# Order of the projection units in the mixer's input phase: the sample tiles of the first two blocks and the first tiles of the blocks that follow

A Trainium2 kernel in raw Bass, reviewed for correctness before it was run.

## The reference

~~~python
import jax, jax.numpy as jnp
from jax import lax
import numpy as np
D_MODEL = 1024
BATCH = 1
SEQ = 1024
DEPTH = 2
DEC_BATCH = 8
DEC_SEQ = 4
PAST_LEN = 2048
PAGE_SIZE = 128
N_MIXERS = 4
GROUP_W = D_MODEL // N_MIXERS
HEAD_DIM = 64
N_HEADS = GROUP_W // HEAD_DIM
CONV_W = 3
DIL_PAIRS = ((128, 1), (512, 4), (2048, 16))
DIL_BLOCK = 128
MAX_WINDOW = 2048
DSA_TOPK = 256
DSA_QBLOCK = 128
IDX_HEADS = 4
IDX_DIM = 32
CHUNK = 128
GMLP_GROUPS = 4
ROPE_THETA = 500000.0
ROPE_FRAC = 4
D_FF = -(-8 * D_MODEL // (3 * 256)) * 256
EPS = 1e-6
SPLIT_SIZES = (GROUP_W,) * 9 + (IDX_HEADS * IDX_DIM, IDX_DIM, IDX_HEADS) + (GROUP_W,) * 2
PROJ_COLS = sum(SPLIT_SIZES)
ATTN_SCALE = HEAD_DIM ** -0.5
kernel_name = "hymba_conv_dilated_dsa_gmlp_step"
def rmsnorm(x, g):
    xf = x.astype(jnp.float32)
    y = xf * lax.rsqrt(jnp.mean(xf * xf, axis=-1, keepdims=True) + EPS)
    return (y * g.astype(jnp.float32)).astype(x.dtype)
def layernorm(x, g, b):
    xf = x.astype(jnp.float32)
    mu = jnp.mean(xf, axis=-1, keepdims=True)
    var = jnp.mean(jnp.square(xf - mu), axis=-1, keepdims=True)
    y = (xf - mu) * lax.rsqrt(var + EPS) * g.astype(jnp.float32) + b.astype(jnp.float32)
    return y.astype(x.dtype)
def rope(x, pos):
    rot = x.shape[-1] // ROPE_FRAC
    half = rot // 2
    inv = jnp.float32(ROPE_THETA) ** (-jnp.arange(half, dtype=jnp.float32) / half)
    ang = pos.astype(jnp.float32)[:, None] * inv[None, :]
    cos = jnp.cos(ang)[:, None, :]
    sin = jnp.sin(ang)[:, None, :]
    xf = x.astype(jnp.float32)
    x1, x2 = xf[..., :half], xf[..., half:rot]
    out = jnp.concatenate([x1 * cos - x2 * sin, x2 * cos + x1 * sin, xf[..., rot:]], axis=-1)
    return out.astype(x.dtype)
def split_proj(h, w_in):
    offs = np.cumsum(SPLIT_SIZES)[:-1].tolist()
    return jnp.split(h @ w_in, offs, axis=-1)
def heads(t):
    return t.reshape(t.shape[:-1] + (N_HEADS, HEAD_DIM))
def take_rows(a, idx):
    return jax.vmap(lambda ab, ib: ab[ib])(a, idx)
def conv3(ext, w):
    T = ext.shape[1] - (CONV_W - 1)
    return sum(w[i] * ext[:, i:i + T] for i in range(CONV_W))
def dilated_prompt(q, k, v, window, dil):
    B, S, H, Dh = q.shape
    span = window // dil
    unit = dil * DIL_BLOCK
    Lp = -(-S // unit) * unit
    nb = Lp // unit
    def classes(t):
        t = jnp.pad(t, ((0, 0), (0, Lp - S), (0, 0), (0, 0)))
        t = t.reshape(B, Lp // dil, dil, H, Dh).transpose(0, 2, 1, 3, 4)
        return t.reshape(B, dil, nb, DIL_BLOCK, H, Dh)
    def with_prev(t):
        prev = jnp.pad(t[:, :, :-1], ((0, 0), (0, 0), (1, 0), (0, 0), (0, 0), (0, 0)))
        return jnp.concatenate([prev, t], axis=3)
    qc = classes(q)
    kk = with_prev(classes(k))
    vv = with_prev(classes(v))
    s = jnp.einsum('brnqhd,brnkhd->brnhqk', qc, kk).astype(jnp.float32) * ATTN_SCALE
    i = jnp.arange(DIL_BLOCK)[:, None]
    j = jnp.arange(2 * DIL_BLOCK)[None, :]
    gap = DIL_BLOCK + i - j
    blk_ok = (jnp.arange(nb)[:, None, None] > 0) | (j[None] >= DIL_BLOCK)
    valid = (gap >= 0) & (gap <= span) & blk_ok
    s = jnp.where(valid[None, None, :, None], s, -jnp.inf)
    lse = jax.nn.logsumexp(s, axis=-1)
    p = jnp.exp(s - lse[..., None])
    o = jnp.einsum('brnhqk,brnkhd->brnqhd', p, vv.astype(jnp.float32))
    o = o.reshape(B, dil, Lp // dil, H, Dh).transpose(0, 2, 1, 3, 4).reshape(B, Lp, H, Dh)[:, :S]
    lse = lse.transpose(0, 1, 2, 4, 3).reshape(B, dil, Lp // dil, H)
    lse = lse.transpose(0, 2, 1, 3).reshape(B, Lp, H)[:, :S]
    return o, lse
def dilated_sample(q, k_ext, v_ext, window, dil):
    T = q.shape[1]
    wb = k_ext.shape[1] - T
    span = window // dil
    idx = wb + jnp.arange(T)[:, None] - dil * jnp.arange(span + 1)[None, :]
    valid = idx >= 0
    idxc = jnp.maximum(idx, 0)
    kg = k_ext[:, idxc]
    vg = v_ext[:, idxc]
    s = jnp.einsum('bthd,btjhd->bthj', q, kg).astype(jnp.float32) * ATTN_SCALE
    s = jnp.where(valid[None, :, None, :], s, -jnp.inf)
    lse = jax.nn.logsumexp(s, axis=-1)
    p = jnp.exp(s - lse[..., None])
    o = jnp.einsum('bthj,btjhd->bthd', p, vg.astype(jnp.float32))
    return o, lse
def merge_by_denominator(outs, lses):
    wts = jax.nn.softmax(jnp.stack(lses), axis=0)
    return jnp.sum(wts[..., None] * jnp.stack(outs), axis=0)
def indexer_scores(qi, wi, ki):
    sc = jax.nn.relu(jnp.einsum('bthd,bsd->bths', qi.astype(jnp.float32), ki.astype(jnp.float32)))
    return jnp.einsum('bth,bths->bts', wi.astype(jnp.float32), sc)
def attend_gathered(q, kg, vg, valid):
    s = jnp.einsum('bthd,btkhd->bthk', q, kg).astype(jnp.float32) * ATTN_SCALE
    s = jnp.where(valid[:, :, None, :], s, -jnp.inf)
    p = jax.nn.softmax(s, axis=-1)
    return jnp.einsum('bthk,btkhd->bthd', p.astype(vg.dtype), vg)
def dsa_prompt(q, k, v, qi, ki, wi):
    B, S = q.shape[:2]
    topk = min(DSA_TOPK, S // 4)
    nb = S // DSA_QBLOCK
    def blockify(t):
        return jnp.moveaxis(t.reshape((B, nb, DSA_QBLOCK) + t.shape[2:]), 1, 0)
    tpos = jnp.arange(S, dtype=jnp.int32).reshape(nb, DSA_QBLOCK)
    spos = jnp.arange(S, dtype=jnp.int32)
    def one_block(args):
        qb, qib, wib, tp = args
        I = indexer_scores(qib, wib, ki)
        I = jnp.where(spos[None, None, :] <= tp[None, :, None], I, -jnp.inf)
        _, idx = lax.top_k(I, topk)
        valid = idx <= tp[None, :, None]
        return attend_gathered(qb, take_rows(k, idx), take_rows(v, idx), valid)
    out = lax.map(one_block, (blockify(q), blockify(qi), blockify(wi), tpos))
    return jnp.moveaxis(out, 0, 1).reshape(B, S, N_HEADS, HEAD_DIM)
def dsa_sample(q, k_new, v_new, qi, ki_new, wi, ck, cv, cki, page_table):
    DB, T = q.shape[:2]
    page = ck.shape[1]
    P = page_table.shape[1] * page
    L = P + T
    topk = min(DSA_TOPK, L // 4)
    ki_past = cki[page_table].reshape(DB, P, IDX_DIM)
    ki_all = jnp.concatenate([ki_past, ki_new.astype(ki_past.dtype)], axis=1)
    tp = P + jnp.arange(T, dtype=jnp.int32)
    I = indexer_scores(qi, wi, ki_all)
    I = jnp.where(jnp.arange(L, dtype=jnp.int32)[None, None, :] <= tp[None, :, None], I, -jnp.inf)
    _, idx = lax.top_k(I, topk)
    valid = idx <= tp[None, :, None]
    in_past = idx < P
    pidx = jnp.minimum(idx, P - 1)
    phys = jnp.take_along_axis(page_table, (pidx // page).reshape(DB, -1), axis=1).reshape(idx.shape)
    off = pidx % page
    nidx = jnp.clip(idx - P, 0, T - 1)
    kg = jnp.where(in_past[..., None, None], ck[phys, off], take_rows(k_new, nidx).astype(ck.dtype))
    vg = jnp.where(in_past[..., None, None], cv[phys, off], take_rows(v_new, nidx).astype(cv.dtype))
    return attend_gathered(q, kg, vg, valid)
def spatial_gate(vn, w_s, b_s):
    B, S = vn.shape[:2]
    T = min(S, CHUNK)
    vc = vn.reshape(B, S // T, T, GMLP_GROUPS, GROUP_W // GMLP_GROUPS)
    wm = (w_s * jnp.tril(jnp.ones((CHUNK, CHUNK), w_s.dtype)))[:, :T, :T]
    s = jnp.einsum('gts,bnsgc->bntgc', wm, vc) + b_s[:, :T].T[None, None, :, :, None]
    return s.reshape(B, S, GROUP_W)
def mixer_prompt(h, w_in, conv_w, ln_g, ln_b, w_s, b_s):
    (a_h, a_b, a_c, b_q, b_k, b_v, c_q, c_k, c_v, c_qi, c_ki, c_wi, d_u, d_v) = split_proj(h, w_in)
    B, S = h.shape[:2]
    pos = jnp.arange(S, dtype=jnp.int32)
    u = a_c * a_h
    ext = jnp.pad(u, ((0, 0), (CONV_W - 1, 0), (0, 0)))
    out_a = a_b * conv3(ext, conv_w)
    st_a = ext[:, -(CONV_W - 1):]
    qb, kb, vb = rope(heads(b_q), pos), rope(heads(b_k), pos), heads(b_v)
    res = [dilated_prompt(qb, kb, vb, w, d) for (w, d) in DIL_PAIRS]
    out_b = merge_by_denominator([r[0] for r in res], [r[1] for r in res]).astype(h.dtype)
    nwin = min(MAX_WINDOW, S)
    qc, kc, vc = rope(heads(c_q), pos), rope(heads(c_k), pos), heads(c_v)
    qi = rope(c_qi.reshape(B, S, IDX_HEADS, IDX_DIM), pos)
    ki = rope(c_ki[:, :, None, :], pos)[:, :, 0]
    out_c = dsa_prompt(qc, kc, vc, qi, ki, c_wi)
    out_d = d_u * spatial_gate(layernorm(d_v, ln_g, ln_b), w_s, b_s)
    m = jnp.concatenate([out_a, out_b.reshape(B, S, GROUP_W), out_c.reshape(B, S, GROUP_W), out_d], axis=-1)
    return m, (st_a, kb[:, S - nwin:], vb[:, S - nwin:], kc, vc, ki)
def mixer_sample(h, conv_buf, kb_buf, vb_buf, ck, cv, cki, page_table, w_in, conv_w, ln_g, ln_b, w_s, b_s):
    (a_h, a_b, a_c, b_q, b_k, b_v, c_q, c_k, c_v, c_qi, c_ki, c_wi, d_u, d_v) = split_proj(h, w_in)
    DB, T = h.shape[:2]
    P = page_table.shape[1] * ck.shape[1]
    pos = P + jnp.arange(T, dtype=jnp.int32)
    u = a_c * a_h
    ext = jnp.concatenate([conv_buf.astype(u.dtype), u], axis=1)
    out_a = a_b * conv3(ext, conv_w)
    st_a = ext[:, -(CONV_W - 1):]
    qb, kb, vb = rope(heads(b_q), pos), rope(heads(b_k), pos), heads(b_v)
    k_ext = jnp.concatenate([kb_buf.astype(kb.dtype), kb], axis=1)
    v_ext = jnp.concatenate([vb_buf.astype(vb.dtype), vb], axis=1)
    res = [dilated_sample(qb, k_ext, v_ext, w, d) for (w, d) in DIL_PAIRS]
    out_b = merge_by_denominator([r[0] for r in res], [r[1] for r in res]).astype(h.dtype)
    qc, kc, vc = rope(heads(c_q), pos), rope(heads(c_k), pos), heads(c_v)
    qi = rope(c_qi.reshape(DB, T, IDX_HEADS, IDX_DIM), pos)
    ki = rope(c_ki[:, :, None, :], pos)[:, :, 0]
    out_c = dsa_sample(qc, kc, vc, qi, ki, c_wi, ck, cv, cki, page_table).astype(h.dtype)
    vn = layernorm(d_v, ln_g, ln_b)
    out_d = d_u * spatial_gate(vn, w_s, b_s)
    m = jnp.concatenate([out_a, out_b.reshape(DB, T, GROUP_W), out_c.reshape(DB, T, GROUP_W), out_d], axis=-1)
    return m, (st_a, kb, vb, kc, vc, ki, vn)
def finish(x, m, w_o, g_post_mix, g_pre_ffn, g_post_ffn, w_gate, w_up, w_down):
    x = x + rmsnorm(m @ w_o, g_post_mix)
    h = rmsnorm(x, g_pre_ffn)
    f = (jax.nn.silu(h @ w_gate) * (h @ w_up)) @ w_down
    return x + rmsnorm(f, g_post_ffn)
def setup_inputs(seed: int = 0) -> dict:
    key = jax.random.key(seed)
    ks = jax.random.split(key, 24)
    n_pages = PAST_LEN // PAGE_SIZE
    n_pool = (5 * DEC_BATCH * n_pages) // 4
    wb = min(MAX_WINDOW, PAST_LEN)
    def nrm(k, shape, s=1.0):
        return s * jax.random.normal(k, shape, jnp.float32)
    perm = jax.random.permutation(ks[8], n_pool)
    page_table = perm[:DEC_BATCH * n_pages].reshape(DEC_BATCH, n_pages).astype(jnp.int32)
    return {
        "x_prompt": nrm(ks[0], (BATCH, SEQ, D_MODEL)),
        "x_sample": nrm(ks[1], (DEC_BATCH, DEC_SEQ, D_MODEL)),
        "cache_conv_a": nrm(ks[2], (DEPTH, DEC_BATCH, CONV_W - 1, GROUP_W)),
        "cache_k_b": nrm(ks[3], (DEPTH, DEC_BATCH, wb, N_HEADS, HEAD_DIM)),
        "cache_v_b": nrm(ks[4], (DEPTH, DEC_BATCH, wb, N_HEADS, HEAD_DIM)),
        "cache_k_c": nrm(ks[5], (DEPTH, n_pool, PAGE_SIZE, N_HEADS, HEAD_DIM)),
        "cache_v_c": nrm(ks[6], (DEPTH, n_pool, PAGE_SIZE, N_HEADS, HEAD_DIM)),
        "cache_kidx_c": nrm(ks[7], (DEPTH, n_pool, PAGE_SIZE, IDX_DIM)),
        "page_table": page_table,
        "w_in": nrm(ks[9], (DEPTH, D_MODEL, PROJ_COLS), D_MODEL ** -0.5),
        "conv_w_a": nrm(ks[10], (DEPTH, CONV_W, GROUP_W), 0.5),
        "ln_g_d": 1.0 + nrm(ks[11], (DEPTH, GROUP_W), 0.05),
        "ln_b_d": nrm(ks[12], (DEPTH, GROUP_W), 0.02),
        "w_s_d": nrm(ks[13], (DEPTH, GMLP_GROUPS, CHUNK, CHUNK), CHUNK ** -0.5),
        "b_s_d": 1.0 + nrm(ks[14], (DEPTH, GMLP_GROUPS, CHUNK), 0.1),
        "w_o": nrm(ks[15], (DEPTH, D_MODEL, D_MODEL), D_MODEL ** -0.5),
        "w_gate": nrm(ks[16], (DEPTH, D_MODEL, D_FF), D_MODEL ** -0.5),
        "w_up": nrm(ks[17], (DEPTH, D_MODEL, D_FF), D_MODEL ** -0.5),
        "w_down": nrm(ks[18], (DEPTH, D_FF, D_MODEL), D_FF ** -0.5),
        "g_pre_mix": 1.0 + nrm(ks[19], (DEPTH, D_MODEL), 0.05),
        "g_post_mix": 1.0 + nrm(ks[20], (DEPTH, D_MODEL), 0.05),
        "g_pre_ffn": 1.0 + nrm(ks[21], (DEPTH, D_MODEL), 0.05),
        "g_post_ffn": 1.0 + nrm(ks[22], (DEPTH, D_MODEL), 0.05),
    }
def reference(x_prompt, x_sample, cache_conv_a, cache_k_b, cache_v_b, cache_k_c, cache_v_c, cache_kidx_c,
              page_table, w_in, conv_w_a, ln_g_d, ln_b_d, w_s_d, b_s_d, w_o, w_gate, w_up, w_down,
              g_pre_mix, g_post_mix, g_pre_ffn, g_post_ffn):
    xp, xs = x_prompt, x_sample
    p_states, s_states = [], []
    for l in range(DEPTH):
        mixw = (w_in[l], conv_w_a[l], ln_g_d[l], ln_b_d[l], w_s_d[l], b_s_d[l])
        ffw = (w_o[l], g_post_mix[l], g_pre_ffn[l], g_post_ffn[l], w_gate[l], w_up[l], w_down[l])
        mp, sp = mixer_prompt(rmsnorm(xp, g_pre_mix[l]), *mixw)
        xp = finish(xp, mp, *ffw)
        ms, ss = mixer_sample(rmsnorm(xs, g_pre_mix[l]), cache_conv_a[l], cache_k_b[l], cache_v_b[l],
                              cache_k_c[l], cache_v_c[l], cache_kidx_c[l], page_table, *mixw)
        xs = finish(xs, ms, *ffw)
        p_states.append(sp)
        s_states.append(ss)
    p_conv_a, p_k_b, p_v_b, p_k_c, p_v_c, p_kidx_c = [jnp.stack(t) for t in zip(*p_states)]
    s_conv_a, s_k_b, s_v_b, s_k_c, s_v_c, s_kidx_c, s_v_d = [jnp.stack(t) for t in zip(*s_states)]
    return (xp, xs, p_conv_a, p_k_b, p_v_b, p_k_c, p_v_c, p_kidx_c,
            s_conv_a, s_k_b, s_v_b, s_k_c, s_v_c, s_kidx_c, s_v_d)
_drawn_inputs = setup_inputs
def setup_inputs(seed=0):
    import zlib
    import numpy as np
    out = dict(_drawn_inputs(seed))
    spreads = {}
    factors = {'ln_b_d': 2.872}
    for name, (base, spread) in spreads.items():
        noise = np.random.default_rng([zlib.crc32(name.encode()), seed]).standard_normal(out[name].shape)
        drawn = base * np.exp(spread * noise) if base else spread * noise
        out[name] = __import__('jax').numpy.asarray(drawn.astype(out[name].dtype))
    for name, factor in factors.items():
        out[name] = (out[name] * factor).astype(out[name].dtype)
    return out
~~~

## The kernel before

This version passed the check below.

Parts that the change does not touch are left out, as marked.

~~~python
from contextlib import ExitStack, contextmanager
import numpy as np
import concourse.bass as bass
from concourse import mybir
ALU = mybir.AluOpType
ACT = mybir.ActivationFunctionType
AX = mybir.AxisListType
F32 = mybir.dt.float32
BF16 = mybir.dt.bfloat16
I32 = mybir.dt.int32
F32R = mybir.dt.float32r
P = 128
D = 1024
DEPTH = 2
SEQ = 1024
DB, DT = 8, 4
PAST = 2048
PAGE = 128
PAGES = PAST // PAGE
POOL_PAGES = 5 * DB * PAGES // 4
GW = 256
NH, HD = 4, 64
IXH, IXD = 4, 32
TOPK = 256
FF = 2816
EPS = 1e-6
SCALE = HD ** -0.5
THETA = 500000.0
NEG = -1e30
SLOTS = [7, 6, 3, 2, "s", 5, 4]
N_COUNTED = 4
MASKED = ["s", 7, 6, 5, 4, 3, 2]
KC = D // P
FC = FF // P
NS = DB * DT
TILES = SEQ // P + 1
PT = SEQ // P
T = SEQ + NS
TH = T // 3
NBANK = 8
C_AH, C_AB, C_AC, C_BQ, C_BK, C_BV, C_CQ, C_CK, C_CV = (i * GW for i in range(9))
C_IX = 9 * GW
IXW = IXH * IXD + IXD + IXH
C_DU = C_IX + IXW
C_DV = C_DU + GW
PROJ = C_DV + GW
FAR_TILES = (PAST - 512) // 16 * DT // P
NEAR_TILES = 512 // P
BT = FAR_TILES + NEAR_TILES
CT = PAGES
BLOCKS = [[(C_IX, IXW)], [(C_CV, GW)], [(C_CQ, GW)], [(C_CK, GW)], [(C_DV, GW)], [(C_AH, P), (C_AC, P)], [(C_AH + P, P), (C_AC + P, P)],
          [(C_BQ, GW)], [(C_BK, GW)], [(C_BV, GW)], [(C_AB, GW)], [(C_DU, GW)]]
KIN = PAST // 512 * DB * P
PAGES_AT = 170720
PAGE_SLOTS, PAGES_FIRST = 12, 6
EARLY_END = PAGES_AT + 4 * (KIN + 2 * KC * GW + P + NS + P + NS + 4 * len(SLOTS))
GAINS_AT = 228704
SBUF_END = 229344
FIRST_LEFT, NEXT_LEFT = 6 * P, 2 * TH
FIRST_GATHERS = 12
ROOT_AT = 224000
def tok(n):
    return P if n < PT else NS
def cols(n):
    return slice(n * P, n * P + tok(n))
# ... lines 66 to 70 left out
def constants():
# ... lines 72 to 90 left out
    out["own_col"] = np.tile((b[None, :] == np.arange(DB)[:, None]).astype(np.float32)[:, None, :],
                             (1, NH, 1)).reshape(1, DB * P).repeat(P, 0)
    out["rep_heads"] = np.tile(np.eye(NS, dtype=np.float32), (1, NH))
# ... lines 94 to 106 left out
    out["own_step"] = ((b[:, None] == b[None, :]) & (t[:, None] <= t[None, :])).astype(np.float32)
    pos = np.zeros((TILES, P), np.float32)
    pos[:PT] = np.arange(SEQ).reshape(PT, P)
    pos[PT, :NS] = PAST + t
    for name, half in (("rope_h", HD // 8), ("rope_i", IXD // 8)):
        inv = np.float32(THETA) ** (-np.arange(half, dtype=np.float32) / np.float32(half))
# ... lines 113 to 117 left out
CONST = constants()
# ... lines 119 to 122 left out
def program(nc, io):
    nc.disable_value_cache = True
    with ExitStack() as es:
# ... lines 126 to 128 left out
        def sb(name, shape, dt=F32, stack=es):
            return stack.enter_context(nc.sbuf_tensor(name + c.tag, shape, dt))
        def sem(name):
            s = es.enter_context(nc.semaphore(name))
# ... lines 133 to 146 left out
        def phase(hold=True):
            with ExitStack() as st:
                own = ExitStack()
                c.phase_sems = []
                c.layer_sem = lambda name: c.phase_sems.append(own.enter_context(nc.semaphore(name + c.tag))) or c.phase_sems[-1]
# ... lines 152 to 162 left out
        c.ps = es.enter_context(nc.psum_tensor("ps", [P, NBANK, 512], F32))
        c.xpark = nc.dram_tensor("xpark", (P, KC * T), F32, kind="Internal").ap()
        c.apark = nc.dram_tensor("apark", (P, FC * T), F32, kind="Internal").ap()
        c.ident = sb("ident", [P, P])
        c.ones = sb("ones", [P, P])
        c.eps = sb("eps", [P, 1])
        c.rope_h = sb("rope_h", [P, TILES, HD // 2])
        c.rope_i = sb("rope_i", [P, TILES, IXD // 2])
        c.page_rows, c.rows_next = sb("page_rows", [P, DB * PAGES // 4], I32), sb("rows_next", [P, DB * PAGES // 4], I32)
        c.x_at = nc.sbuf_base
# ... lines 173 to 193 left out
def load_x(c, st):
    nc, io, ps, xT, hT = c.nc, c.io, c.ps, c.xT, c.hT
    PIECES = ((0, 3), (3, 6), (6, TILES))
    at = lambda p_: slice(PIECES[p_][0] * P, min(PIECES[p_][1] * P, T))
    wide = lambda p_: at(p_).stop - at(p_).start
    xt = nc.alloc_sbuf_tensor_at("x_tok", [P, TILES, D], F32, offset=c.m_at)
    W_SQ = 4
    sb = lambda n, shape, dt=F32: c.sb(n, shape, dt, stack=st)
# ... lines 202 to 205 left out
    s = lambda n: c.layer_sem(f"x_{n}")
    x_in = [s(f"in{n}") for n in range(TILES)]
    ident_in, table_in, g_in, rope_in, ones_set, placed, spread, rows_set, turned, kept_1, kept_2, squared, summed, rooted, inverted, h_done = (
        s(n) for n in ("ident_in", "table_in", "g_in", "rope_in", "ones_set", "placed", "spread", "rows_set", "turned", "kept_1", "kept_2", "squared",
                       "summed", "rooted", "inverted", "h_done"))
    NB_TURN = 6
    with nc.Block() as block:
        @block.sync
        def _(sp):
            sp.dma_start(tables[:, :], io["page_table"].rearrange("b p -> (b p)").rearrange("(o n) -> o n", o=1)).then_inc(table_in, 16)
            sp.dma_start(page_step[:, :], io["page_step"]).then_inc(table_in, 16)
            sp.dma_start(c.ident[:, :], io["ident"]).then_inc(ident_in, 16)
            for n in range(TILES):
                src = io["x_prompt"][0, n * P:n * P + P, :] if n < PT else io["x_sample"].rearrange("b t d -> (b t) d")
                sp.dma_start(xt[:tok(n), n, :], src).then_inc(x_in[n], 16)
            sp.dma_start(g, gain(io["g_pre_mix"], 0)).then_inc(g_in, 16)
            load_columns(c, sp, 0, 0)
            load_columns(c, sp, 1, 0)
            load_index_constants(c, sp)
            sp.dma_start(c.rope_h[:, :, :], io["rope_h"].rearrange("p (n w) -> p n w", n=TILES)).then_inc(rope_in, 16)
            sp.dma_start(c.rope_i[:, :, :], io["rope_i"].rearrange("p (n w) -> p n w", n=TILES)).then_inc(rope_in, 16)
            for p_, (_, end) in enumerate(PIECES):
                sp.wait_ge(kept_1, end)
# ... lines 229 to 240 left out
        def _(pe):
            def turn(*tiles):
                for n in tiles:
                    m = tok(n)
                    pe.wait_ge(x_in[n], 16)
# ... lines 246 to 270 left out
        def _(act):
            def keep_first(n):
                act.wait_ge(turned, 2 * n + 1)
                act.activation(xT[:, 0:4, cols(n)], ps[:, 2 * n % NB_TURN, :].rearrange("p (k t) -> p k t", k=4)[:, :, 0:tok(n)],
                               ACT.Copy).then_inc(kept_1, 1)
            def keep(*tiles):
                for n in tiles:
                    act.wait_ge(turned, 2 * n + 2)
                    act.activation(xT[:, 4:8, cols(n)], ps[:, (2 * n + 1) % NB_TURN, :].rearrange("p (k t) -> p k t", k=4)[:, :, 0:tok(n)],
# ... lines 280 to 303 left out
        def _(dve):
            def keep(*tiles):
                for n in tiles:
                    dve.wait_ge(turned, 2 * n + 1)
                    dve.tensor_copy(xT[:, 0:4, cols(n)], ps[:, 2 * n % NB_TURN, :].rearrange("p (k t) -> p k t", k=4)[:, :, 0:tok(n)]).then_inc(kept_1, 1)
# ... lines 309 to 330 left out
def mixer_buffers(c, st):
# ... lines 332 to 336 left out
    c.acT = c.xT[:, 6:8, :]
    c.v = {"b": sb("v_b", [P, TILES, GW]), "c": sb("v_c", [P, TILES, GW])}
    c.chunk = {"b": 2, "c": 4}
    c.wi = sb("wi", [P, TILES, IXH])
    c.mask_c = sb("mask_c", [P, P * PT * (PT + 1) // 2], BF16)
    c.mask_s = sb("mask_s", [NS, PAST + NS], BF16)
    c.vn = sb("vn", [P, TILES, GW])
    c.ext_p = sb("ext_p", [P, 2, SEQ + 2])
    c.ext_s = sb("ext_s", [P, 2, DB, DT + 2])
# ... lines 346 to 390 left out
    late = c.xT[:, 4:8, :].rearrange("p k t -> p (k t)")
    rooms = [(late, 0, 2), (c.ext_p[:, :, :].rearrange("p k t -> p (k t)"), 0, 2), (c.vn[:, :, :].rearrange("p t n -> p (t n)"), 0, 2),
             (late, 2, 4), (c.ki_in[:, :, :, :].rearrange("p i b d -> p (i b d)"), 0, 4)]
    return [room[:, 1024 * i:1024 * i + 1024] for room, a, e in rooms for i in range(a, e)]
def gather_sample_page(c, pool, which, ci, b, slot):
    entry = b * (CT // 4) + ci
    pages = c.io[f"cache_{which}_c"].rearrange("l g (j c) h d -> (l g j) (c h d)", c=4)
    pool.indirect_dma_start(page_slots(c)[slot], None, pages,
                            bass.IndirectOffsetOnAxis(ap=c.page_rows[:, entry:entry + 1], axis=0)).then_inc(c.pages_in[slot], 16)
def mask_at(n):
    return slice(P * n * (n + 1) // 2, P * (n + 1) * (n + 2) // 2)
def mix_in(c, st):
    nc, io, ps, hT, l = c.nc, c.io, c.ps, c.hT, c.l
    sb = lambda name, shape, dt=F32: c.sb(name, shape, dt, stack=st)
    s = c.layer_sem
    W = c.W
    c.phase_sems.extend(c.early_sems)
    NSTAGE = 4
    stage = sb("stage", [P, NSTAGE, GW])
    part = sb("sample_part", [P, GW])
    r1, r2 = sb("rope_1", [P, 5, HD // 4]), sb("rope_2", [P, 5, HD // 4])
    st6, mv, ln_r = sb("ln_stats", [P, TILES, 6]), sb("ln_mv", [P, TILES, 2]), sb("ln_r", [P, TILES])
    NKS = PAST + NS
    score = {n: sb(f"score_{n}", [P, (n + 1) * P])[:, :] for n in range(TOPK // P, PT)}
    score["s"] = c.acT.rearrange("p k t -> p (k t)")[:NS, 0:NKS]
    junk = {x: c.mask_s[:, :] if x == "s" else c.mask_c[:, mask_at(x)] for x in score}
    causal, rep_heads, sum_heads, new_ok, bounds = c.causal, c.rep_heads, c.sum_heads, c.new_ok, c.bounds
    w_cols = sb("wi_col", [P, 1])
    late_v, late_e = c.vn[:, :, :].rearrange("p n t -> p (n t)"), c.ext_p[:, :, :].rearrange("p k t -> p (k t)")
    relu = late_v[:, 0:2048].rearrange("p (h t) -> p h t", h=IXH)
    ixz = late_v[:, 0:1024].rearrange("p (b t) -> p b t", b=DB)
    ixf, R = late_v[:, 1024:1152], late_v[:, 1152:1664]
    qi4 = c.acT.rearrange("p k t -> p (k t)")[:NS, 0:IXH * P].rearrange("p (h r d) -> p h r d", h=IXH, r=4)
    qi_tok = late_v[:NS, 2176:2304]
    ki4 = late_e[:, 0:NSTAGE * P].rearrange("p (e r d) -> p e r d", e=NSTAGE, r=4)
    ki_t = late_e[:, 0:1024].rearrange("p (b t) -> p b t", b=DB)
    own = late_e[:, 1024:2048].rearrange("p (b t) -> p b t", b=DB)
    late_k = c.ki_in[:, :, :, :].rearrange("p a b t -> p (a b t)")
    at_k = [0]
    def of_pages(rows, n):
        at_k[0] += n
        return late_k[:rows, at_k[0] - n:at_k[0]]
    equal = of_pages(P, NKS // 2).bitcast(BF16)
    ln_g, ln_b = of_pages(P, GW), of_pages(P, GW)
    cw = of_pages(P, 6).rearrange("p (k i) -> p k i", k=2)
    buf = of_pages(2 * DB, GW)
    NST = 2 + 2 * DB
    state, state_t = of_pages(P, 2 * NST).rearrange("p (k i) -> p k i", k=2), of_pages(NST, GW)
    ws, wT = (of_pages(P, 4 * P).rearrange("p (g t) -> p g t", g=4) for _ in range(2))
    w4 = of_pages(NS, 4 * NS).rearrange("p (g t) -> p g t", g=4)
    b_pair = of_pages(2, 4 * P).rearrange("p (k n t) -> p k n t", k=2, n=2)
    of_half = of_pages(2, P)
    tril, rep_step, own_step = of_pages(P, P), of_pages(DT, NS), of_pages(NS, NS)
    assert at_k[0] <= PAST // 512 * DB * P
    by_dve, by_act = SLOTS[:N_COUNTED], SLOTS[N_COUNTED:]
    ND, NSL = N_COUNTED, len(SLOTS)
    at = {x: slice(j, j + 1) for j, x in enumerate(SLOTS)}
    rows = {x: NS if x == "s" else P for x in SLOTS}
    count, sign, bound, exact = (sb(f"sel_{n}", [P, NSL]) for n in ("count", "sign", "bound", "exact"))
    prefix, cand, ok, low, high, flip = (sb(f"sel_{n}", [P, NSL], I32) for n in ("prefix", "cand", "ok", "low", "high", "flip"))
    rank_max = sb("rank_max", [P, NSL])
    w_in, ki_sem, in_, late_in = c.w_in, c.ki_sem, c.const_in, s("late_in")
    part_kept = s("part_kept")
    proj_done, freed_act, freed_dve = s("proj_done"), s("proj_freed_act"), s("proj_freed_dve")
    rope_1, rope_2, roped = s("rope_1"), s("rope_2"), s("roped")
    tp_done, tp_freed = s("tp_done"), s("tp_freed")
    staged_out = [s(f"staged_out{i}") for i in range(NSTAGE)]
    v_out = s("v_out")
    mv_set, mv_done, ln_rooted, ln_inv, ln_1, ln_2, ln_done, stats_done = (
        s(f"ln_{n}") for n in ("set", "mv", "rooted", "inv", "1", "2", "done", "stats_done"))
    heads_done, relud, relu_used = s("ix_heads"), s("ix_relu"), s("ix_relu_used")
    names = ("zeroed", "qi4", "ixq_turned", "ixf", "ixz", "w_col", "ki_turned", "ki_copied", "s_heads", "s_relu", "s_sum",
             "s_kept", "step", "cand", "counted", "ended", "unsigned", "sel", "united", "mask")
    q = {n: s(f"ix_{n}") for n in names}
    buf_turned, buf_set, ws_turned, ws_masked, w4_made, w4_masked, gated, gate_kept = (
        s(f"side_{n}") for n in ("buf_turned", "buf_set", "ws_turned", "ws_masked", "w4_made", "w4_masked", "gated", "gate_kept"))
    tap, state_set, state_turned, state_copied, state_out = (s(f"conv_{n}") for n in ("tap", "state_set", "state_turned", "state_copied", "state_out"))
    blocks = BLOCKS
    IX, CV, CQ, CK, DV, A0, A1, BQ, BK, BV, AB, DU = range(len(blocks))
    ROWS = (IX, CV, CQ, CK, DV, BQ, BK, BV)
    loads, at_w = [], [0, 0]
    for g, parts in enumerate(blocks):
        at_w[g % 2] += 16 * len(parts)
        loads.append(at_w[g % 2])
    T0, T1 = 5, 3
    units = [(g, n, 0) for g, tiles in ((IX, range(T0)), (CV, range(T1)), (IX, range(T0, TILES)), (CV, range(T1, TILES))) for n in tiles]
    for g in range(CQ, len(blocks)):
        units += [(g, n, 0) for n in range(TILES)] if g in ROWS else [(g, e, th) for e in range(2) for th in range(3)]
    NU = len(units)
    first = {g: min(i for i, u in enumerate(units) if u[0] == g) for g in range(len(blocks))}
    block_end = [max(i for i, u in enumerate(units) if u[0] == g) + 1 for g in range(len(blocks))]
    roping = [i for i, (g, n, _) in enumerate(units) if g in (IX, CQ, CK, BQ, BK)]
    rope_at = {i: r for r, i in enumerate(roping)}
    NTP = len(roping)
    TURN_LAG = 4
    chunks = [(n, a, min(512, (n + 1) * P - a)) for n in range(TOPK // P, PT) for a in range(0, (n + 1) * P, 512)]
    HC = PAST // 512
    NCONST, NLATE = 16 * 6, 16 * 12
    CHUNK_AT = T0 + T1
    SAMPLE_AT = CHUNK_AT + len(chunks)
    SPREAD_AT = SAMPLE_AT + HC + 3
    BITS = 31
    CONST_AT, LN_AT, TAP_AT, GATE_AT = first[A0], first[A0] + 1, first[BQ] + 1, first[BK]
    NGATE = PT // 2 + 1
    jobs = [("step", j) for j in range(BITS)] + [("end", 0)] + [("mask", j) for j in range(len(MASKED))]
    cost = {"step": lambda j: 5000, "end": lambda j: 8000, "mask": lambda j: 500 + 4.6 * (NKS if MASKED[j] == "s" else (MASKED[j] + 1) * P)}
    ends = [sum(cost[kind](j) for kind, j in jobs[:x + 1]) for x in range(len(jobs))]
    SLOT_TILES = range(TOPK // P, PT)
    due, done_by = -5000, {}
    for i in range(SPREAD_AT, NU):
        due += ((3500 if units[i][1] < PT else 1500) - (900 if i in rope_at else 0)) if units[i][0] in ROWS else 4300
        done_by[i] = sum(e <= due for e in ends)
    left = slice(NEXT_LEFT if l else FIRST_LEFT, T)
    wide = left.stop - left.start
    assert T0 * P <= FIRST_LEFT and T0 * P <= NEXT_LEFT
    NORM_AT = T0 - 1
    second = slice(3 * P, 6 * P)
    g_y, g_x, rstd_y, rstd_x = c.gains[:, 2, :], c.gains[:, 3, :], c.rstd_y[:, 0:wide], c.rstd_x[:, 0:wide]
    left_inv, left_scaled, left_x, left_sq, left_side, left_kept, left_sum, left_root, left_inv_x, left_h = (
        s(f"left_{n}") for n in ("inv", "scaled", "x", "sq", "side", "kept", "sum", "root", "inv_x", "h"))
    second_inv, second_h = s("second_inv"), s("second_h")
    bank = [i % 2 if i < SPREAD_AT else (0, 1, 5, 6, 7)[(i - SPREAD_AT) % 5] for i in range(NU)]
    turn_bank = [2 if i + TURN_LAG < SPREAD_AT or r % 2 else 4 for r, i in enumerate(roping)]
    turned_before = [max((x for x in range(r) if turn_bank[x] == turn_bank[r]), default=None) for r in range(NTP)]
    before = [max((j for j in range(i) if bank[j] == bank[i]), default=None) for i in range(NU)]
    of_dve = [g in (AB, DU) or g in (A0, A1) and n == 1 for g, n, _ in units]
    def parts_at(g):
        return T0 if g == IX else T1 if g == CV else 0
    def wait_freed(eng, i):
        eng.wait_ge(freed_dve if of_dve[i] else freed_act, sum(of_dve[j] == of_dve[i] for j in range(i + 1)))
    def staged(r, e):
        return sum(units[roping[x]][0] in (IX, CK, BK) for x in range(r) if x % NSTAGE == e)
    def kv_rows(name, n):
        if n < PT:
            return io["p_" + name][l][0].rearrange("s h d -> s (h d)")[n * P:(n + 1) * P]
        return io["s_" + name][l].rearrange("b t h d -> (b t) (h d)")
    def kidx_rows(n):
        return io["p_kidx_c"][l][0][n * P:(n + 1) * P] if n < PT else io["s_kidx_c"][l].rearrange("b t d -> (b t) d")
    with nc.Block() as block:
        @block.sync
        def _(sp):
            sp.dma_start(late_e[:, 1024:2048], io["own_col"]).then_inc(in_, 16)
            if l:
                sp.wait_ge(left_x, KC)
                sp.dma_start(c.xpark.rearrange("p (k t) -> p k t", k=KC)[:, :, left], c.xT[:, :, left]).then_inc(c.x_last_parked, 16)
            nv = 0
            for i, (g, n, _) in enumerate(units):
                m = tok(n)
                if g in (CV, BV):
                    wait_freed(sp, i)
                    sp.dma_start(kv_rows("v_c" if g == CV else "v_b", n), c.v["c" if g == CV else "b"][:m, n, :]).then_inc(v_out, 16)
                    nv += 1
                if i in rope_at:
                    r = rope_at[i]
                    sp.wait_ge(roped, r + 1)
                    if g == IX:
                        sp.dma_start(kidx_rows(n), stage[:m, r % NSTAGE, 4 * IXD:5 * IXD]).then_inc(staged_out[r % NSTAGE], 16)
                    elif g in (CK, BK):
                        sp.dma_start(kv_rows("k_c" if g == CK else "k_b", n), stage[:m, r % NSTAGE, :]).then_inc(staged_out[r % NSTAGE], 16)
                if i + 1 == block_end[g] and g + 2 < len(blocks):
                    sp.wait_ge(proj_done, i + 1)
                    load_columns(c, sp, g + 2, l)
                if i == SPREAD_AT:
                    sp.wait_ge(q["ki_turned"], HC)
                    sp.dma_start(ln_g, io["ln_g_d"][l].rearrange("(o n) -> o n", o=1).to_broadcast([P, GW])).then_inc(late_in, 16)
                    sp.dma_start(ln_b, io["ln_b_d"][l].rearrange("(o n) -> o n", o=1).to_broadcast([P, GW])).then_inc(late_in, 16)
                    for k in range(2):
                        sp.dma_start(cw[:, k, :], io["conv_w_a"][l].rearrange("i (k p) -> p k i", p=P)[:, k, :]).then_inc(late_in, 16)
                    sp.dma_start(buf, io["cache_conv_a"][l].rearrange("b i n -> (b i) n")).then_inc(late_in, 16)
                    sp.dma_start(ws, io["w_s_d"][l].rearrange("g t s -> t g s")).then_inc(late_in, 16)
                    for n_ in range(2):
                        sp.dma_start(b_pair[:, :, n_, :], io["b_s_d"][l].rearrange("(k e) t -> e k t", k=2)).then_inc(late_in, 16)
                    sp.dma_start(of_half, io["of_half"]).then_inc(late_in, 16)
# ... lines 564 to 566 left out
                if i == first[BV]:
                    sp.wait_ge(ln_done, TILES)
                    sp.dma_start(io["s_v_d"][l].rearrange("b t n -> (b t) n"), c.vn[:NS, PT, :]).then_inc(v_out, 16)
                    nv += 1
                    sp.wait_ge(state_copied, 1)
# ... lines 572 to 580 left out
        def _(pe):
            def project(i):
                g, n, th = units[i]
                if i == 0 or units[i - 1][0] != g:
                    pe.wait_ge(w_in[g % 2], loads[g])
                if before[i] is not None:
                    wait_freed(pe, before[i])
                if l == 0 and i == 3:
                    pe.wait_ge(second_h, KC)
                if i >= T0 + T1:
                    pe.wait_ge(left_h, KC)
                if g in ROWS:
                    m, w = tok(n), sum(x for _, x in blocks[g])
                    if n == parts_at(g):
                        for k in range(KC):
                            pe.matmul(ps[k % 4 * NS:k % 4 * NS + NS, bank[i], GW:GW + w], hT[:, k, cols(PT)], W[:, g % 2, k, 0:w],
                                            start=(k < 4), stop=(k >= 4), skip_group_check=True)
                    if n == PT:
                        pe.wait_ge(in_, NCONST)
                        pe.wait_ge(part_kept, ROWS.index(g) + 1)
                        pe.matmul(ps[:m, bank[i], 0:w], sum_heads[:, :], part[:, 0:w], start=True, stop=True).then_inc(proj_done, 1)
                        return
# ... lines 603 to 609 left out
            def turn(r):
                g, n, _ = units[roping[r]]
                m = tok(n)
                pe.wait_ge(roped, r + 1)
                if turned_before[r] is not None:
                    pe.wait_ge(tp_freed, turned_before[r] + 1)
                if g == IX:
                    srcs = [stage[:m, r % NSTAGE, 0:P], ki4[:m, r % NSTAGE, :, :].rearrange("p r d -> p (r d)")]
                else:
# ... lines 619 to 631 left out
            def turn_queries():
# ... lines 633 to 635 left out
                pe.wait_ge(in_, NCONST)
                pe.matmul(ps[:, 3, P:P + IXH], rep_heads[:, :], c.wi[:NS, PT, :], start=True, stop=True).then_inc(q["ixq_turned"], 1)
            def turn_pages(ch):
                if ch == 0:
# ... lines 640 to 682 left out
            def gate(x):
                if x:
                    pe.wait_ge(gate_kept, x)
                else:
                    pe.wait_ge(w4_masked, 4)
                    pe.wait_ge(state_copied, 1)
                tiles = range(2 * x, min(2 * x + 2, TILES))
                for k in range(2):
                    if tiles[0] < PT:
                        out, bias = ps[:, 3, k * 2 * P:(k + 1) * 2 * P], b_pair[:, k, :, :].rearrange("p n t -> p (n t)")
                    else:
                        out = ps[:, 3, k * 2 * P:k * 2 * P + NS].rearrange("p (b t) -> p b t", b=DB)
                        bias = b_pair[:, k, 0, 0:DT].unsqueeze(1).to_broadcast([2, DB, DT])
                    pe.matmul(out, of_half, bias, start=(k == 0), stop=False, skip_group_check=True)
                for j, n in enumerate(tiles):
                    m = tok(n)
                    pe.wait_ge(ln_done, n + 1)
                    for g in range(4):
                        out = ps[64 * (g % 2):64 * (g % 2) + 64, 3, g // 2 * 2 * P + j * P:g // 2 * 2 * P + j * P + m]
                        ins = pe.matmul(out, c.vn[:m, n, g * 64:(g + 1) * 64], wT[:, g, :] if n < PT else w4[:, g, :],
                                        start=False, stop=True, skip_group_check=True)
                ins.then_inc(gated, 1)
# ... lines 705 to 745 left out
        def _(act):
            def unload(i):
                g, n, th = units[i]
                act.wait_ge(proj_done, i + 1)
                if g in ROWS:
                    m = tok(n)
                    if n == parts_at(g):
# ... lines 753 to 755 left out
                    if i in rope_at:
                        r = rope_at[i]
                        if r >= NSTAGE:
                            act.wait_ge(tp_done, r - NSTAGE + 1)
                            if staged(r, r % NSTAGE):
                                act.wait_ge(staged_out[r % NSTAGE], 16 * staged(r, r % NSTAGE))
                        w = IXW if g == IX else GW
                        dst = stage[:m, r % NSTAGE, 0:w]
                    else:
                        w = GW
                        dst = c.vn[:m, n, :] if g == DV else c.v["c" if g == CV else "b"][:m, n, :]
                    act.activation(dst, src[:, 0:w], ACT.Copy).then_inc(freed_act, 1)
                    return
# ... lines 769 to 802 left out
            def unturn(r):
                g, n, _ = units[roping[r]]
                m, x = tok(n), "c" if g in (CQ, CK) else "b"
                act.wait_ge(tp_done, r + 1)
                dst = c.mT[:, c.chunk[x]:c.chunk[x] + 2, cols(n)] if g in (CQ, BQ) else c.kT[x][:, :, cols(n)]
                act.activation(dst, ps[:, turn_bank[r], 0:2 * P].rearrange("p (q t) -> p q t", q=2)[:, :, 0:m], ACT.Copy).then_inc(tp_freed, 1)
            def keep_index(r):
                n = units[roping[r]][1]
                m = tok(n)
                act.wait_ge(tp_done, r + 1)
                if n == 0:
                    act.wait_ge(c.x_parked, 32)
                if n == T0:
                    act.wait_ge(c.x_last_parked, 16)
                act.activation(c.qiT[:, cols(n)], ps[:, 2, 0:m], ACT.Copy)
                act.activation(c.kiT[:, cols(n)], ps[:, 2, P:P + m], ACT.Copy).then_inc(tp_freed, 1)
            def keep_gate(x):
                act.wait_ge(gated, x + 1)
                m = 2 * P if 2 * x + 1 < TILES else NS
                act.activation(c.mT[:, 6:8, 2 * x * P:2 * x * P + m], ps[:, 3, :].rearrange("p (k t) -> p k t", k=2)[:, :, 0:m],
                               ACT.Copy).then_inc(gate_kept, 1)
# ... lines 824 to 842 left out
            for i in range(NU):
                if i - TURN_LAG in rope_at and units[i - TURN_LAG][0] == IX:
                    keep_index(rope_at[i - TURN_LAG])
                elif i - TURN_LAG in rope_at:
# ... lines 847 to 861 left out
                if i == LN_AT:
                    act.wait_ge(mv_done, TILES)
                    act.activation(ln_r[:, :], mv[:, :, 1], ACT.Sqrt, bias=c.eps[:, 0:1]).then_inc(ln_rooted, 1)
                if 0 <= i - GATE_AT < NGATE:
# ... lines 866 to 874 left out
        def _(pool):
# ... lines 876 to 880 left out
            pool.wait_ge(late_in, NLATE)
            for n in range(TILES):
                m = tok(n)
                pool.tensor_scalar(c.vn[:m, n, :], c.vn[:m, n, :], mv[:m, n, 0:1], ln_r[:m, n:n + 1],
                                   ALU.subtract, ALU.mult).then_inc(ln_1, 1)
            for n in range(TILES):
                m = tok(n)
                pool.wait_ge(ln_1, n + 1)
                pool.tensor_tensor(c.vn[:m, n, :], c.vn[:m, n, :], ln_g[:m], ALU.mult).then_inc(ln_2, 1)
            for n in range(TILES):
                m = tok(n)
                pool.wait_ge(ln_2, n + 1)
# ... lines 893 to 907 left out
        def _(dve):
# ... lines 909 to 914 left out
            def rotate(i):
                g, n, _ = units[i]
                r = rope_at[i]
                m, e = tok(n), rope_at[i] % NSTAGE
                H, w, tab = (5, IXD, c.rope_i) if g == IX else (4, HD, c.rope_h)
                rot = w // 4
                half = rot // 2
# ... lines 922 to 932 left out
                last = dve.tensor_tensor(x[:, :, 0:rot], r1[:m, 0:H, 0:rot], r2[:m, 0:H, 0:rot], ALU.add)
                if g == IX:
                    last.then_inc(rope_2, 1)
                    dve.wait_ge(rope_2, r + 1)
                    if r >= NSTAGE:
                        dve.wait_ge(tp_done, r - NSTAGE + 1)
                    dve.tensor_copy(ki4[:m, r % NSTAGE, :, :], stage[:m, e, 4 * IXD:5 * IXD].unsqueeze(1).to_broadcast([m, 4, IXD]))
                    if n == PT:
                        dve.tensor_copy(qi_tok, stage[:m, e, 0:IXH * IXD])
                    last = dve.tensor_copy(c.wi[:m, n, :], stage[:m, e, 5 * IXD:IXW])
                last.then_inc(roped, 1)
            def index_scores(k):
                n, a, w = chunks[k]
                I = score[n]
# ... lines 947 to 957 left out
            def repeat_queries():
                dve.wait_ge(roped, TILES)
                dve.wait_ge(c.x_parked, 32)
                dve.wait_ge(c.x_last_parked, 16)
# ... lines 962 to 1089 left out
            def multiply(i):
                g, e, th = units[i]
                a, b = th * TH, (th + 1) * TH
                dve.wait_ge(proj_done, i + 1)
# ... lines 1094 to 1149 left out
            for i in range(NU):
                g, n, th = units[i]
                if i in rope_at:
                    rotate(i)
# ... lines 1154 to 1197 left out
def attend(c, st):
# ... lines 1199 to 1214 left out
    S = sb("scores", [P, 2, 2, SEQ])
    PTs = sb("probs_t", [P, 2, PT, P])
    rep, inv_cols = sb("inv_rows", [P, 2, 2, HD]), sb("inv_cols", [P, 2, P])
    mx, nmx, sm = sb("row_max", [P, 2, 2, 2]), sb("row_min", [P, 2, 2]), sb("row_sum", [P, 2, 2])
# ... lines 1219 to 1221 left out
    order = "cb"
    jobs = [(x, n, p) for x in order for n in reversed(range(PT)) for p in range(2)]
    J = len(jobs)
    pieces = [(j, a, min(512, (n + 1) * P - a)) for j, (x, n, p) in enumerate(jobs) for a in range(0, (n + 1) * P, 512)]
# ... lines 1226 to 1228 left out
    O_BANK, K_BANK, S_BANK = 4, 5, 7
    s_bank = lambda i: 2 if i in (1, 3) else 0
    s_before = lambda i: max((x for x in range(i) if s_bank(x) == s_bank(i)), default=None)
    NFIRST = 4
    V_BANK, G_BANK = {"c": S_BANK, "b": K_BANK + 1}, {"c": K_BANK, "b": S_BANK}
    tiles = {"b": BT, "c": CT}
    QB = 4
    qz = {x: of_h(2, DB, 32) for x in "bc"}
    SS = {x: of_h(tiles[x] * P + NS) for x in "bc"}
# ... lines 1238 to 1243 left out
    NSLOT = len(slots)
    chunks = {"b": [(0, FAR_TILES), (FAR_TILES, NEAR_TILES)], "c": [(4 * i, 4) for i in range(CT // 4)]}
    kitems = [(x, ci, a, nt, b) for x in order for ci, (a, nt) in enumerate(chunks[x]) for b in range(DB)]
    NK = len(kitems)
    items = [("k", *it) for it in kitems] + [("v", *it) for it in kitems]
    NQ = NK // QB
    NQ_C = len(chunks["c"]) * DB // QB
# ... lines 1251 to 1281 left out
    ALL_SCORES = 2 * NQ + 2
    def half(i, hf):
        nt = kitems[i][3]
        return 2 * hf, min(2, nt - 2 * hf)
    pgroups = [(x, a, min(4, tiles[x] - a)) for x in order for a in range(0, tiles[x], 4)]
    pgroups = [g for g in pgroups if g[0] == "c"] + [("c", CT, 0)] + [g for g in pgroups if g[0] == "b"] + [("b", BT, 0)]
    NPC = sum(g[0] == "c" for g in pgroups)
    LOAD, STRETCH = 2.3, 1.9
# ... lines 1290 to 1357 left out
    with nc.Block() as block:
# ... lines 1359 to 1384 left out
        def _(pe):
# ... lines 1386 to 1474 left out
            def value_group(g):
                x, ci, a, nt, b0 = kitems[QB * g]
                u = b0 // QB
                if g in (0, NQ_C):
# ... lines 1479 to 1481 left out
                    for h in range(2):
                        pe.matmul(ps[:, V_BANK[x], h * GW:(h + 1) * GW], PSs[x][:NS, tiles[x], :], c.v[x][:NS, PT, :],
                                  start=(h == 0), stop=False, skip_group_check=True)
                for j in range(QB):
# ... lines 1486 to 1593 left out
        def _(dve):
            spills = [0]
            def bias_scores(i):
                j, a, w = pieces[i]
                x, n, p = jobs[j]
                N = (n + 1) * P
# ... lines 1600 to 1640 left out
            def soft(x):
                xi, N = order.index(x), tiles[x] * P
                dve.wait_ge(q["qk"], ALL_SCORES if x == "b" else scores_done(NQ_C - 1, 1) + 1)
                spills[0] += 1
# ... lines 1645 to 1729 left out
def channel(c, st):
# ... lines 1731 to 1752 left out
    RING_AT = PAGES_AT - 512
# ... lines 1754 to 1760 left out
    HT = T // 2
    QT = HT // 2
    HK = KC // 2
# ... lines 1764 to 1770 left out
    x_comb = place("x_comb", c.x_at, [P, KC, T], F32R)
    K1, K2, T1, T2 = slice(0, HK), slice(HK, KC), slice(0, HT), slice(HT, T)
    comb_hi["s7"], comb_raw["s7"], comb_lo["s7"] = x_comb[:, K1, T1], xT[:, K2, T1], x_comb[:, K2, T1]
    comb_hi["s6"], comb_raw["s6"], comb_lo["s6"] = x_comb[:, K2, T2], xT[:, K1, T2], x_comb[:, K1, T2]
    A11, A12, A21, A22 = xT[:, K1, T1], xT[:, K2, T1], xT[:, K1, T2], xT[:, K2, T2]
    combs = {"s5": (A11, A12, ALU.add), "s1": (A11, A22, ALU.add), "s2": (A21, A22, ALU.add), "s7": (A12, A22, ALU.subtract),
             "s6": (A21, A11, ALU.subtract)}
    comb_nth = {n: i + 1 for i, n in enumerate(combs)}
    operand = [(act_hi[:, K1, T1], act_lo[:, K1, T1]), (act_hi[:, K2, T2], act_lo[:, K2, T2])] + \
              [(comb_hi[n], comb_lo[n]) for n in ("s1", "s5", "s2", "s7", "s6")]
    def hole(name, base, k):
# ... lines 1782 to 1785 left out
    NT = 4
# ... lines 1787 to 1792 left out
    PAIRS = (FC - 2) // 2
    NQ = 2 * PAIRS
    NP = 7 * NQ
# ... lines 1796 to 1800 left out
    S, R, PB, V = half(0), half(2), half(4), half(6)
# ... lines 1802 to 1806 left out
    BY_DVE = 7
    summed_by = [sum(len(weight(x)) > 1 for x in range(m + 1)) for m in range(NP)]
    order = [0, 1] + [f_of(pair, i) for pair in range(PAIRS) for i in range(2)]
    NX = 12
    x_ring = place("a_in", RING_AT, [P, NX, TH])
    NEAR = 16
# ... lines 1813 to 1817 left out
    GROUPS = ((0, 8), (8, 14), (14, 22))
# ... lines 1819 to 1826 left out
    NU = 3 * KC
    group_of = [next(g for g, (a, b) in enumerate(GROUPS) if a <= i < b) for i in range(FC)]
    assert HI0B_AT + 7168 <= GAINS_AT and rest + 4 * FC * TH <= over and at_scr + 640 + 4096 <= GAINS_AT
    NYT, EARLY_Y = 8, 10
    yt = place("y_tok", PAGES_AT, [P, NYT, 512])
    assert 2048 * NYT <= 16 * T
    y_halves = [(n, half_) for n in range(5) for half_ in range(2)] + [(n, half_) for half_ in range(2) for n in range(5, TILES)]
    NYH = len(y_halves)
    y_ready = [KC * ((n * P + tok(n) - 1) // TH) + 4 * half_ + 4 for n, half_ in y_halves]
# ... lines 1836 to 1839 left out
    NPRE = 4
# ... lines 1841 to 1847 left out
    UPS = [n for n in range(len(seq)) if up(n)]
# ... lines 1849 to 1884 left out
    with nc.Block() as block:
        @block.sync
        def _(sp):
# ... lines 1888 to 1899 left out
            def park_pair(pair, which):
                sp.wait_ge(a_mul, 4 * pair + which + 1)
                tile, i, t = ((a12, 1, T1), (a21, 0, T2), (t1[1], 0, T1), (t3[1], 1, T2))[which]
                sp.dma_start(apark[:, f_of(pair, i), t], tile[:, :]).then_inc(a_out[which], 16)
            def load_a(x):
# ... lines 1905 to 1980 left out
            def store_y(i):
                (n, half_), m = y_halves[i], tok(y_halves[i][0])
                w = slice(512 * half_, 512 * half_ + 512)
                sp.wait_ge(y_kept_dve if y_by_dve[i] else y_kept_act, y_nth[i])
                dst = io["y_prompt"][0, n * P:n * P + m, w] if n < PT else io["y_sample"].rearrange("b t d -> (b t) d")[:, w]
                sp.dma_start(dst, yt[:m, i % NYT, :]).then_inc(y_out[i % NYT], 16)
            x1_at = (3, 9, 17)
# ... lines 1988 to 2739 left out
_INS = ["x_prompt", "x_sample", "cache_conv_a", "cache_k_b", "cache_v_b", "cache_k_c", "cache_v_c", "cache_kidx_c", "page_table",
        "w_in", "conv_w_a", "ln_g_d", "ln_b_d", "w_s_d", "b_s_d", "w_o", "w_gate", "w_up", "w_down",
        "g_pre_mix", "g_post_mix", "g_pre_ffn", "g_post_ffn"]
_OUTS = [("y_prompt", (1, SEQ, D)), ("y_sample", (DB, DT, D)), ("p_conv_a", (DEPTH, 1, 2, GW)),
# ... lines 2744 to 2748 left out
def build(nc, shapes):
    io = {n: nc.dram_tensor(f"in_{n}", sh, dt, kind="ExternalInput").ap() for n, (sh, dt) in shapes.items()}
    for n, sh in _OUTS:
        io[n] = nc.dram_tensor(f"out_{n}", sh, F32, kind="ExternalOutput").ap()
# ... lines 2753 to 2763 left out
~~~

## The change

The change rearranges the early projection schedule in `mix_in`. The short sample tile (`PT`) of the index block and of the `CV` block no longer runs directly after its own block's last prompt tile. One full-size unit of the next block (`CV` tile 3, then `CQ` tile 0) is issued first, so the tensor engine has dense work before each sample tile. All other positions and the total number of units stay as they were, and every derived table (`first`, `block_end`, `roping`, `bank`, `before`) is recomputed from `units`.

~~~diff
--- before.py
+++ after.py
@@ -472,11 +472,12 @@
     for g, parts in enumerate(blocks):
         at_w[g % 2] += 16 * len(parts)
         loads.append(at_w[g % 2])
     T0, T1 = 5, 3
-    units = [(g, n, 0) for g, tiles in ((IX, range(T0)), (CV, range(T1)), (IX, range(T0, TILES)), (CV, range(T1, TILES))) for n in tiles]
+    units = [(g, n, 0) for g, tiles in ((IX, range(T0)), (CV, range(T1)), (IX, range(T0, PT)), (CV, (T1,)), (IX, (PT,)), (CV, range(T1 + 1, PT)),
+                                                 (CQ, (0,)), (CV, (PT,))) for n in tiles]
     for g in range(CQ, len(blocks)):
-        units += [(g, n, 0) for n in range(TILES)] if g in ROWS else [(g, e, th) for e in range(2) for th in range(3)]
+        units += [(g, n, 0) for n in range(g == CQ, TILES)] if g in ROWS else [(g, e, th) for e in range(2) for th in range(3)]
     NU = len(units)
     first = {g: min(i for i, u in enumerate(units) if u[0] == g) for g in range(len(blocks))}
     block_end = [max(i for i, u in enumerate(units) if u[0] == g) + 1 for g in range(len(blocks))]
     roping = [i for i, (g, n, _) in enumerate(units) if g in (IX, CQ, CK, BQ, BK)]
~~~

## The check

The check is the build for the chip, then a run in the instruction-level simulator with its race detector on. The run must end, and the outputs must be finite and agree with the reference within bounds. The ways it can end:

A. it passes
B. a data race: two accesses to the same memory (SBUF, PSUM or DRAM) that nothing orders, a PSUM bank conflict among them
C. a semaphore race: a wait that different increments can meet, or an increment or clear that is not ordered with a wait and can change what the wait sees
D. deadlock or hang: instructions wait on each other for ever, whether the build finds the cycle, the simulator stops, or the run times out
E. NaN or inf turns up in an output or on the way
F. wrong values: finite, but they differ from the reference by more than the check allows
G. a read of memory that was never written or still holds another tile's data, or an access out of bounds
H. the build refuses the kernel: no space, an operand or instruction that the hardware rules do not allow, or a check of the builder such as low-precision accumulation
I. the chip stops the program with an error

## The review, before the run

**New order.** IX 0–4 are units 0–4, CV 0–2 are 5–7, IX 5–7 are 8–10, and CV 3 is 11. IX 8 is 12, CV 4–7 are 13–16, CQ 0 is 17, CV 8 is 18, and CQ 1–8 are 19–26. `range(g == CQ, TILES)` starts CQ at 1, so no unit is lost or doubled and NU is unchanged.

**Weights: safe.** `block_end[IX]` becomes 13 and `block_end[CV]` 19. CQ is loaded into slot 0 after `proj_done` 13, and CK into slot 1 after 19. Each change of block re-waits `pe.wait_ge(w_in[g % 2], loads[g])`. The returns to CV at 18 and CQ at 19 wait for values already reached or on their way.

**Banks: safe.** `bank` and `before` are computed from position. Unit 12 waits for unit 10 to be freed and unit 18 for unit 16. Every unit up to 18 is unloaded by ACT, so the `freed_act` counts match.

**Roping, stage slots and turns: safe.** The rank order is unchanged: IX 8 is still r=8 and CQ 0 is r=9. IX 8 is turned and kept around iteration 16, before `SAMPLE_AT` = 8 + 10 = 18. IX 5–7 keep units 8–10, so the score chunks see their keys at the same iterations as before.

**DMA out: safe.** The sync loop follows `units`. Its waits on `freed_act`, `roped` and `proj_done` come in the order in which they are produced.

**Deadlock: none found.** Unit 12 needs `part_kept` 1 from unload(8). Unit 18 needs 2 from unload(11).

**Least trust: `part`.** There is one buffer, `part = sb("sample_part", [P, GW])`, shared by all row blocks.
- PE makes a block's sample partials at `n == parts_at(g)`.
- ACT copies them out in that unit's unload. The copy is not shown, but `part_kept` has to count it.
- PE reads `part[:, 0:w]` at `n == PT`.

In the old order each block's write and read were finished before the next block's write. IX wrote at 8 and read at 11, then CV wrote at 12. The reuse was protected by `act.wait_ge(proj_done, i + 1)`: unload(12) waited for 13, which implies that PE's read in unit 11 was done.

The new lifetimes overlap:
- IX: `parts_at` is 5, so it is written in unload(8) and read by PE in unit 12.
- CV: `parts_at` is 3, so it is written in unload(11).
- CQ: `parts_at` is 0, so it is written in unload(17), while CV's read is in unit 18.

Unload(11) waits only for `proj_done` 12, which is unit 11 itself. PE's read in unit 12 waits for unit 10 to be freed, for the constants, and for `part_kept >= ROWS.index(IX) + 1 = 1`, met since unload(8). Nothing shown makes ACT wait for that read or makes PE wait for the write. The Trainium skill's architecture page ("The Big Picture") says engines run in parallel and synchronise only through semaphores. ACT's write of `part[:, 0:256]` and PE's read of `part[:, 0:164]` are therefore unordered. Units 17 and 18 repeat the pattern, with `part_kept >= 2` against the third write.

The values would be wrong as well. If the write lands first, the `sum_heads` matmul sums CV partials into the sample's index queries, keys and weights. A higher threshold on `part_kept` would not help, because the IX data would already be gone. The cure is two `part` buffers, or an ACT wait for the previous block's sample unit before the copy, or the old order.

**Could hidden code order it?** If PE's score matmuls ran before `project(12)` and waited on an ACT relu issued after unload(11), the race would become a deterministic wrong value. The scores of chunk 4 need the tile turned in iteration 12, so projecting before scoring is the likelier order. A guard in the hidden ACT lines is unlikely, since the old order did not need one.

**Numerics, shapes, space:** unchanged.

Chances: A 4%, B 78%, C 2%, D 2%, E 1%, F 11%, G 1%, H 1%, I 0%.

Forecast: B

## The result

The version failed with a data race.

~~~text
RaceCondition: Single-core race (core 0)
WRITE(sample_part_0) without proper synchronization with prior op READ(sample_part_0) which is PE instruction #239, but this WRITE is only synchronized with PE instructions through #232.
Prior Instruction I-754 :  PE Matmult wait:S[part_kept_0]>=1 out=[dt.float32@ps_set:[[4096, 32], [1, 164]]] in=[dt.float32@sample_part_0_set:[[256, 128], [1, 164]], dt.float32@sum_heads_55_set:[[32, 128], [1, 32]]] start_tensor_calc=True stop_tensor_calc=True tile_size=(128, 32) tile_position=(0, 0)  update:S[proj_done_0]++1
Current Instruction I-2164 : ACT Activation wait:S[proj_done_0]>=12 out=[dt.float32@sample_part_0_set:[[256, 128], [1, 256]]] in=[dt.float32@ps_set+768:[[4096, 128], [1, 256]], 0, 1, 0] func=ActivationFunctionType.Copy  update:S[part_kept_0]++1
~~~

## The repair

A later version passed the same check. Against the failing version:

~~~diff
--- before.py
+++ after.py
@@ -467,30 +467,30 @@
     tap, state_set, state_turned, state_copied, state_out = (s(f"conv_{n}") for n in ("tap", "state_set", "state_turned", "state_copied", "state_out"))
     blocks = BLOCKS
     IX, CV, CQ, CK, DV, A0, A1, BQ, BK, BV, AB, DU = range(len(blocks))
     ROWS = (IX, CV, CQ, CK, DV, BQ, BK, BV)
     loads, at_w = [], [0, 0]
     for g, parts in enumerate(blocks):
         at_w[g % 2] += 16 * len(parts)
         loads.append(at_w[g % 2])
     T0, T1 = 5, 3
-    units = [(g, n, 0) for g, tiles in ((IX, range(T0)), (CV, range(T1)), (IX, range(T0, PT)), (CV, (T1,)), (IX, (PT,)), (CV, range(T1 + 1, PT)),
-                                                 (CQ, (0,)), (CV, (PT,))) for n in tiles]
+    units = [(g, n, 0) for g, tiles in ((IX, range(T0)), (CV, range(T1)), (IX, range(T0, TILES)), (CV, (3, 4, PT, 5, 6, 7))) for n in tiles]
     for g in range(CQ, len(blocks)):
-        units += [(g, n, 0) for n in range(g == CQ, TILES)] if g in ROWS else [(g, e, th) for e in range(2) for th in range(3)]
+        units += [(g, n, 0) for n in range(TILES)] if g in ROWS else [(g, e, th) for e in range(2) for th in range(3)]
     NU = len(units)
     first = {g: min(i for i, u in enumerate(units) if u[0] == g) for g in range(len(blocks))}
     block_end = [max(i for i, u in enumerate(units) if u[0] == g) + 1 for g in range(len(blocks))]
     roping = [i for i, (g, n, _) in enumerate(units) if g in (IX, CQ, CK, BQ, BK)]
     rope_at = {i: r for r, i in enumerate(roping)}
     NTP = len(roping)
     TURN_LAG = 4
     chunks = [(n, a, min(512, (n + 1) * P - a)) for n in range(TOPK // P, PT) for a in range(0, (n + 1) * P, 512)]
+    chunks[2], chunks[3] = chunks[3], chunks[2]
     HC = PAST // 512
     NCONST, NLATE = 16 * 6, 16 * 12
     CHUNK_AT = T0 + T1
     SAMPLE_AT = CHUNK_AT + len(chunks)
     SPREAD_AT = SAMPLE_AT + HC + 3
     BITS = 31
     CONST_AT, LN_AT, TAP_AT, GATE_AT = first[A0], first[A0] + 1, first[BQ] + 1, first[BK]
     NGATE = PT // 2 + 1
     jobs = [("step", j) for j in range(BITS)] + [("end", 0)] + [("mask", j) for j in range(len(MASKED))]
~~~

## Which parts matter

Each of these was run through the same check:

- only the part of the repair at lines 476 to 479 (from `units = [(g, n, 0) for g, tiles in ((IX, range(T0)), (CV, range(T1)), `) of the failing version: passed the check
- only the part of the repair at lines 488 to 488 (from `HC = PAST // 512`) of the failing version: failed with a data race, as before

## Why

**The fault.** The changed `units` list puts a copy into `part` between IX's own copy into `part` and IX's read of it. There is only one such buffer, `part = sb("sample_part", [P, GW])`, and all row blocks share it.

**Positions after the change.** IX 0–4 are units 0–4, CV 0–2 are 5–7, IX 5–7 are 8–10, CV 3 is unit 11 and the IX sample tile is unit 12. `parts_at` gives T0 = 5 for IX and T1 = 3 for CV. IX's partial sums are therefore made in unit 8 and CV's in unit 11. IX's are read only in unit 12, by the matmul on `part[:, 0:w]`.

**The message fits these numbers.**
- The write is an ACT copy of 256 columns that waits for `S[proj_done_0]>=12`. By `act.wait_ge(proj_done, i + 1)` this is unit 11. Its source is `ps_set+768`, which is bank 1 (512) plus column `GW` (256), and `bank[11]` is 11 % 2 = 1.
- The read is a PE matmul of 164 columns, which is `IXW`, with `wait:S[part_kept_0]>=1`. That is `ROWS.index(IX) + 1`, so it is unit 12. Its increment is the thirteenth of `proj_done`.

The copy waits for twelve increments and the read carries the thirteenth. So ACT is ordered with PE only through #232, while the read is #239. In the other direction, `part_kept` ≥ 1 was already met by IX's own copy. Nothing orders the two accesses.

The same pattern stands one block later. CQ tile 0 is unit 17 and its copy waits for 18. CV's read is unit 18 and makes the nineteenth increment. The tool stopped at the first case, so the second is not shown by a run.

**Why the old order was sound.** IX's read was unit 11 and CV's copy belonged to unit 12. The copy's wait for 13 increments covered the read, although the wait was there for the copy's own PSUM data.

**The repair.** The `units` lines remove the fault, and that part alone passed.
- IX runs to its sample tile first, so its read is unit 11. CV 3 is unit 12 and its copy waits for 13.
- CV then runs 3, 4, `PT`, 5, 6, 7. Its read is unit 14, the fifteenth increment.
- CQ starts again at tile 0, now unit 18, and its copy waits for 19.

Each copy's wait now covers the previous block's read, so this is a cure and not a silencing.

Moving CV's sample tile ahead of tiles 5–7 is not needed for the ordering. By the same counting, the order of the kernel before, with `PT` last, is also ordered.

The line `chunks[2], chunks[3] = chunks[3], chunks[2]` only swaps the two score pieces of tile 4. Alone it failed with the same data race, and the pass without it shows that it is not needed to remove the fault.

**Not settled.** No run shows wrong values from this race. A second `part` buffer, or an ACT wait for the earlier sample unit before the copy, might keep the changed order. Neither was run, and the lines left out do not show whether there is space for the first or whether the second would close a cycle of waits between PE and ACT.

## On a chip

It could do harm on a chip: if ACT's copy for CV landed before PE's read in unit 12, CV's partial sums would enter the sample's index queries, keys and weights, and nothing in the code shown would catch it. This rests on the code and on the architecture page of the Trainium skill, by which engines run in parallel and only semaphores order them. How often the copy would win is not shown, and the report lists the read as the earlier operation.

## The review in hindsight

The review was right and named the exact pair of accesses. The deciding step was to list the lifetime of `part` per block by unit number and then compare it with the wait already in ACT's unload: "Unload(11) waits only for `proj_done` 12, which is unit 11 itself." It also noted that the old order had been covered by this same wait, with the read one unit before the next block's copy, and it found the second occurrence at units 17 and 18.

One sentence is stronger than its support. "The values would be wrong as well" stands without a condition, while the next sentence makes it depend on the write landing first. The report lists the read as the earlier operation, and no run shows a wrong value.

The review listed the old order among the cures. The passing repair returns to the old rule that each block's sample read comes before the next block's copy, with a different place for CV's sample tile.

## What to carry to other kernels

When a schedule is reordered, write down for each shared scratch buffer the position of every write and read, and check that the last read of one use precedes the next write under a wait that counts far enough. A wait placed for another purpose, such as "my own matmul is done", may be all that protects a reuse, and it can stop doing so when the two units swap. Tables that are recomputed from the order, such as the banks here, do not protect a single buffer outside them.
